# A change to a kernel

A Trainium2 kernel in Tile. Each change is traced through the code before it is run; then its result is given, and at the end why.

## The inputs

From the reference program:

~~~python
D_MODEL = 1024
BATCH = 1
SEQ = 256
DEPTH = 1
N_MIXERS = 2
ATT_HEADS = 8
ATT_HEAD_DIM = D_MODEL // ATT_HEADS
MOBA_BLOCK = 256
MOBA_TOPK = 3
MOBA_QUERY_CHUNK = 32
MLSTM_HEADS = 8
MLSTM_DV = D_MODEL // MLSTM_HEADS
MLSTM_DQK = MLSTM_DV // 2
MLSTM_CHUNK = 64
GATE_SOFTCAP = 15.0
D_FF = 4 * D_MODEL
RMS_EPS = 1e-6
N_ATTN_LAYERS = (DEPTH + N_MIXERS - 1) // N_MIXERS
N_MLSTM_LAYERS = DEPTH // N_MIXERS
DEPTH_2 = 2
N_A_LAYERS = DEPTH_2 // 2
N_B_LAYERS = DEPTH_2 - N_A_LAYERS
HGRN_EXPAND = 128
HGRN_HEADS = D_MODEL // HGRN_EXPAND
HGRN_DK = HGRN_EXPAND
HGRN_DV = D_MODEL // HGRN_HEADS
HGRN_D_KEY = HGRN_HEADS * HGRN_DK
HGRN_D_VAL = HGRN_HEADS * HGRN_DV
HGRN_CHUNK = 64
NSA_HEADS = 16
NSA_KV_HEADS = 4
NSA_GROUP = NSA_HEADS // NSA_KV_HEADS
NSA_HEAD_DIM = D_MODEL // NSA_HEADS
NSA_Q_WIDTH = NSA_HEADS * NSA_HEAD_DIM
N_BRANCH = 3
CMP_BLOCK = 32
CMP_STRIDE = 16
CMP_HIDDEN = 256
SEL_BLOCK = 64
N_SELECT = 16
WINDOW = 512
Q_BLOCK = 128
ROPE_THETA = 10000.0
def setup_inputs(seed=0):
    out = dict(first_inputs(seed))
    for name, value in second_inputs(seed + 1).items():
        if name != "x":
            out[name + "_2"] = value
    return out
def setup_inputs(seed=0):
    import zlib
    import numpy as np
    out = dict(_drawn_inputs(seed))
    spreads = {}
    factors = {'ada_b_2': 3.36,
     'norm_mix_2': 8.0,
     'norm_ffn_2': 8.0,
     'hgrn_out_norm_2': 8.0,
     'kv_ada_b_2': 8.0,
     'kv_norm_2': 28.311,
     'nsa_k_norm_2': 28.271,
     'cmp_pos_2': 34.426,
     'nsa_q_norm_2': 28.24}
    for name, (base, spread) in spreads.items():
        noise = np.random.default_rng([zlib.crc32(name.encode()), seed]).standard_normal(out[name].shape)
        drawn = base * np.exp(spread * noise) if base else spread * noise
        out[name] = __import__('jax').numpy.asarray(drawn.astype(out[name].dtype))
    for name, factor in factors.items():
        out[name] = (out[name] * factor).astype(out[name].dtype)
    return out
~~~

## The kernel

This version passes the check below. Parts that the changes do not touch are left out, as marked.

~~~python
import math
from contextlib import ExitStack
import numpy as np
import concourse.bass as bass
import concourse.tile as tile
from concourse import mybir
from concourse._compat import with_exitstack
F32 = mybir.dt.float32
F32R = mybir.dt.float32r
AF = mybir.ActivationFunctionType
ALU = mybir.AluOpType
AX = mybir.AxisListType
P = 128
T = 256
D = 1024
KB = D // P
EPS = 1e-6
NEG = -1e30
LEVELS = (1, 2, 4, 8, 16, 32, 64)
ORDER = np.concatenate([np.arange(P), np.arange(T - 1, P - 1, -1)])
TX = T + 2
SIGMOID, LN_EXP, SILU = 2, 6, 18
VECTORS = ("norm_mix_pre", "norm_mix_post", "norm_ffn_pre", "norm_ffn_post", "norm_mix_2_0", "norm_mix_2_1",
           "norm_ffn_2_0", "norm_ffn_2_1", "kv_norm_2", "hgrn_out_norm_2", "c_2")
COLS, at = {}, 0
for name, n in ([(v, 1 if v == "hgrn_out_norm_2" else KB) for v in VECTORS] + [(f"pos{i}", 16) for i in range(2)]
                + [(f"k_norm{i}", 1) for i in range(3)] + [("q_norm", 1)]
                + [(f"ada_b_2_{l}", 24) for l in range(4)] + [("kv_ada_b_2", 16)]):
    COLS[name] = at, n
    at += n
def layout(inputs):
    a = {k: np.asarray(v) for k, v in inputs.items() if k not in _SKIP}
    a["x"] = a["x"][0].T.reshape(KB, P, T).transpose(1, 0, 2)[:, :, ORDER]
    v = {n: a.pop(n).reshape(-1, P) for n in VECTORS if n in a}
    for n in ("norm_mix_2", "norm_ffn_2", "ada_b_2"):
        for l, row in enumerate(a.pop(n)):
            v[f"{n}_{l}"] = row.reshape(-1, P)
    v["kv_ada_b_2"] = a.pop("kv_ada_b_2").reshape(-1, P)
    for i, pos in enumerate(a.pop("cmp_pos_2")):
        v[f"pos{i}"] = pos.reshape(16, P)
    for i, k in enumerate(a.pop("nsa_k_norm_2")):
        v[f"k_norm{i}"] = np.concatenate([k, k])[None]
    q = a.pop("nsa_q_norm_2").reshape(-1)
    v["q_norm"] = np.concatenate([q, q])[None]
    for n in ("ada_w_2", "kv_ada_w_2"):
        w = a[n].swapaxes(-1, -2)
        a[n] = w.reshape(*w.shape[:-2], -1, P, D)
    a["cols"] = np.concatenate([v[n] for n in COLS]).T
    return a
def constants():
    c = {}
    c["k_ident"] = np.eye(P, dtype=np.float32)
    p = np.arange(P)[:, None]
    s = ORDER[None, :]
    d0 = np.where(p >= s[:, :P], p - s[:, :P], 1e30)
    p = ORDER[P:, None]
    d1 = np.where(p >= s, p - s, 1e30)
    c["k_dist"] = np.concatenate([d0, d1], axis=1).astype(np.float32)
    j = np.arange(P)[:, None]
    t = np.arange(P)[None, :]
    msk = []
    for half in LEVELS[1:]:
        blk = 2 * half
        msk.append((j // blk == t // blk) & (j % blk // half != t % blk // half))
    c["k_pairs"] = np.concatenate(msk + [j < t, j > t], axis=1).astype(np.float32)
    c["k_causal"] = np.concatenate([np.where(m, 0.0, NEG) for m in (t <= j, t >= j)], axis=1).astype(np.float32)
    mean64 = ((j // 64 == t // 64) / 64.0).astype(np.float32)
    ind = np.where((t[:, :32] < 2) & (j // 64 == t[:, :32]), 1 / 64.0, 0.0).astype(np.float32)
    rot = np.zeros((P, P), np.float32)
    for m_ in range(P):
        rot[m_ + 32 if m_ % 64 < 32 else m_ - 32, m_] = -1.0 if m_ % 64 < 32 else 1.0
    inv = (1.0 / (np.float32(10000.0) ** (np.arange(0, 64, 2, dtype=np.float32) / np.float32(64)))).astype(np.float32)
    ang = ORDER.astype(np.float32)[:, None] * inv[None, :]
    cos = np.tile(np.cos(ang).T, (4, 1)).astype(np.float32)
    sin = np.tile(np.sin(ang).T, (4, 1)).astype(np.float32)
    tq = ORDER.reshape(2, P).T[:, :, None]
    cc = np.arange(16)[None, None, :]
    ok = (16 * cc + 31 <= tq) & (cc < 15)
    cm = np.where(ok, 0.0, NEG)
    c["k_nsa"] = np.concatenate(
        [mean64, rot, cos, sin, ind, cm.reshape(P, 32), ok.any(-1).reshape(P, 2)], axis=1).astype(np.float32)
    sel = np.zeros((P, 8, 64), np.float32)
    for i in range(8):
        for u in range(2):
            for c_ in range(15):
                sel[u * 64 + i // 2 * 16 + c_, i, 32 * (i % 2) + 16 * u + c_] = 1.0
    c["k_place"] = sel.reshape(P, 8 * 64)
    return c
class Kern:
    def __init__(self, ctx, tc, a):
        self.ctx, self.tc, self.nc, self.a = ctx, tc, tc.nc, a
        self.n = 0
        e = ctx.enter_context
        self.cpool = e(tc.tile_pool(name="cpool", bufs=1))
        self.apool = e(tc.tile_pool(name="apool", bufs=1))
        self.wpool = e(tc.tile_pool(name="wpool", bufs=3))
        self.spool = e(tc.tile_pool(name="spool", bufs=2))
        self.psum = e(tc.tile_pool(name="psum", bufs=4, space=bass.MemoryType.PSUM))
        eng = mybir.EngineType
        self.bg = self.ada()
        self.low_on_pool = False
        self.bg_due, self.bg_rate = 0.0, 0.0
        self.tasks = []
        self.stream = self.chunks()
        self.loads, self.ahead, self.room, self.splitting = [], [], 1, None
        self.table, self.table_load, self.table_users = None, None, []
    def nm(self, s):
        self.n += 1
        return f"{s}_{self.n}"
    def const(self, shape, name, dt=F32):
        return self.cpool.tile(shape, dt, tag=name, name=name)
    def b8(self, shape, dt=F32):
        return self.apool.tile(shape, dt, tag="b8", name=self.nm("b8"), bufs=9)
    def t1(self, shape, dt=F32):
        return self.spool.tile(shape, dt, tag="t1", name=self.nm("t1"), bufs=11)
    def t2(self, shape, dt=F32):
        return self.spool.tile(shape, dt, tag="t2", name=self.nm("t2"), bufs=4)
    def pc(self, dt):
        return self.apool.tile([P, 12 * P], dt, tag="pc", name=self.nm("pc"))
    def sm(self, tag, shape, dt=F32, bufs=None):
        return self.spool.tile(shape, dt, tag=tag, name=self.nm(tag), bufs=bufs)
    def mm_ps(self):
        return self.psum.tile([P, 512], F32, tag="mm", name=self.nm("mm"), bufs=3)
    def ax_ps(self):
        return self.psum.tile([P, 512], F32, tag="ax", name=self.nm("ax"), bufs=4)
    def gp_ps(self):
        return self.psum.tile([P, 512], F32, tag="gp", name=self.nm("gp"), bufs=1)
    def after(self, ins, names):
        for name in names:
            self.tc.add_manual_dep(
                ins, name, mybir.DependencyInfo(mybir.DependencyClass.NoSync, mybir.DependencyReason.DATA),
                reason="order")
    def act(self, out, in_, func, **kw):
        self.use(func)
        i = self.nc.scalar.activation(out, in_, func, **kw)
        self.after(i.ins, [self.table_load])
        self.table_users.append(i.ins.name)
        return i
    def use(self, func):
        want = {AF.Silu: SILU, AF.Sigmoid: SIGMOID}.get(func, LN_EXP)
        if want != self.table:
            load = mybir.InstLoadActFuncSet(
                act_func_set_id=want, name=self.nc.get_next_instruction_name(),
                engine=mybir.EngineType.Activation, ins=[], outs=[])
            self.nc.scalar.add_instruction(load)
            self.after(load, self.table_users)
            self.table, self.table_load, self.table_users = want, load.name, []
    def chunks(self):
        a = self.a
        cut = lambda w, c0, n=D: [(w[:, c:c + 256], 256) for c in range(c0, c0 + n, 256)]
        w = a["attn_w_qkv"][0]
        for q, k in zip(cut(w, 0), cut(w, D)):
            yield q
            yield k
        yield from cut(w, 2 * D)
        yield from cut(a["attn_w_o"][0], 0)
        F = 4 * D
        for c in range(0, F + 512, 256):
            if c < F:
                yield a["w_up"][0][:, c:c + 256], 256
            if c >= 512:
                yield a["w_down"][0][c - 512:c - 256, :], D
        w = a["hgrn_w_in_2"][0]
        for c in (0, 512):
            for f in range(2):
                yield from cut(w, f * D + c, 512)
        yield from cut(w, 3 * D)
        yield from cut(w, 2 * D)
        yield from cut(a["hgrn_w_out_2"][0], 0)
        yield from self.ffn_chunks(0)
        w = a["nsa_w_kv_2"]
        for c in (0, 1, 2, 4, 3, 5):
            yield from cut(w, c * 256, 256)
        w = a["nsa_w_q_2"][0]
        yield w[:, D:], 48
        yield from cut(w, 0)
        w = a["nsa_w_out_2"][0]
        for k in (0, 512):
            for c in (0, 512):
                yield w[k:k + 512, c:c + 512], 512
        yield from self.ffn_chunks(1)
    def ffn_chunks(self, l):
        w, F = self.a["ffn_w_in_2"][l], self.a["ffn_w_out_2"].shape[1]
        for c in range(0, F + 256, 256):
            if c < F:
                yield w[:, c:c + 256], 256
                yield w[:, F + c:F + c + 256], 256
            if c:
                yield self.a["ffn_w_out_2"][l][c - 256:c, :], D
    def plan(self, step=None):
        if self.loads:
            parts = []
            if self.splitting:
                self.finish(self.splitting)
                self.fetch()
            task = self.parts(*self.loads.pop(0), parts, step)
            next(task)
            self.splitting = task
            self.ahead.append((parts, task))
            self.spawn(task)
    def weights(self):
        if not self.ahead:
            self.plan()
        parts, task = self.ahead.pop(0)
        self.finish(task)
        self.room = 2
        return parts
    def two_weights(self):
        ws = [self.weights(), self.weights()]
        self.room = 1
        return ws
    def fetch(self, pieces=1, between=None):
        nxt = next(self.stream, None)
        if nxt:
            src, cols = nxt
            raw = self.wpool.tile([P, src.shape[0] // P, cols], F32, tag="wraw", name=self.nm("wraw"), bufs=2)
            src, n = src.rearrange("(k p) c -> p k c", p=P), raw.shape[1] // pieces
            for k in range(0, raw.shape[1], n):
                self.nc.sync.dma_start(raw[:, k:k + n, :], src[:, k:k + n, :])
                if between:
                    between(k)
            self.loads.append((raw, cols))
    def parts(self, raw, cols, parts, step=None):
        nc = self.nc
        kb = raw.shape[1]
        step = step or min(kb, max(1, 1024 // cols))
        last = None
        def low(out, x, y):
            if self.low_on_pool:
                nc.gpsimd.tensor_tensor(out, x, y, op=ALU.subtract)
            else:
                self.low = nc.vector.tensor_tensor(out, x, y, op=ALU.subtract).ins.name
        for k in range(0, kb, step):
            hi = self.wpool.tile([P, step, cols], F32R, tag="whi", name=self.nm("whi"), bufs=6)
            lo = self.wpool.tile([P, step, cols], F32R, tag="wlo", name=self.nm("wlo"), bufs=6)
            if last:
                low(*last)
            nc.scalar.copy(hi, raw[:, k:k + step, :])
            last = lo, raw[:, k:k + step, :], hi
            parts += [(hi[:, i, :], lo[:, i, :]) for i in range(step)]
            yield
        low(*last)
    def side(self, shape):
        return self.sm("sc", [P] + shape, bufs=4)
    def spawn(self, task):
        self.tasks.append(task)
    def advance(self, task):
        if task in self.tasks and next(task, self) is self:
            self.tasks.remove(task)
    def finish(self, task):
        for _ in task:
            pass
        if task in self.tasks:
            self.tasks.remove(task)
    def tick(self):
        for t in list(self.tasks):
            self.advance(t)
        if len(self.ahead) < self.room:
            self.plan()
        self.bg_due += self.bg_rate
        while self.bg_due >= 1:
            self.bg_due -= 1
            next(self.bg, None)
    def drain(self, tasks=None):
        while any(t in self.tasks for t in (tasks or self.tasks)):
            self.tick()
    def mm3(self, ps, w, a, start, stop):
        mm = self.nc.tensor.matmul
        mm(ps, w[0], a[0], start=start, stop=False)
        mm(ps, w[0], a[1], start=False, stop=False)
        mm(ps, w[1], a[0], start=False, stop=stop)
    def proj_t(self, w, a, c0, ps, m=P, ks=range(KB)):
        for k in ks:
            hi, lo = w[k]
            self.mm3(ps, (hi[:, c0:c0 + m], lo[:, c0:c0 + m]),
                     (a[0][:, k, :], a[1][:, k, :]), k == 0, k == len(w) - 1)
    def opening(self, tiles, a, step=None):
        for k in range(KB):
            if step:
                step(k)
            for w, c0, ps in tiles:
                self.proj_t(w, a, c0, ps, ks=[k])
    def proj_n(self, w, a, tt, ps):
        sl = slice(tt * P, tt * P + P)
        for k, wk in enumerate(w):
            self.mm3(ps, (a[0][:, k, sl], a[1][:, k, sl]), wk, k == 0, k == len(w) - 1)
    def split(self, src, hi, lo):
        self.nc.scalar.copy(hi, src)
        yield
        self.nc.vector.tensor_tensor(lo, src, hi, op=ALU.subtract)
# ... lines 291 to 295 left out
        def load_x(k):
            nc.sync.dma_start(self.xT[:, k:k + 2, :], a["x"][:, k:k + 2, :])
# ... lines 298 to 314 left out
    def vcol(self, name):
        at, n = COLS[name]
        return self.cols[:, at:at + n]
    def rstd_act(self, ps, n=T, scale=1.0):
        p = ps.shape[0]
        r, h = self.t1([p, n]), self.t1([p, n])
        self.act(r, ps, AF.Ln, scale=scale, bias=self.eps[:p])
        self.act(r, r, AF.Exp, scale=-0.5)
        self.nc.scalar.activation(h, ps, AF.Identity, scale=-0.5 * scale, bias=self.neps[:p])
        return r, h
    def rstd_dve(self, rh, out=None):
        nc = self.nc
        r, h = rh
        t = self.t1(list(r.shape))
        nc.vector.tensor_tensor(t, r, r, op=ALU.mult)
        nc.vector.tensor_tensor(t, t, h, op=ALU.mult)
        out = r if out is None else out
        nc.vector.scalar_tensor_tensor(out, t, 1.5, r, op0=ALU.add, op1=ALU.mult)
        return out
    def operand(self, gain, shift, r, hi, lo):
        nc = self.nc
        for k in range(KB):
            t = self.t1([P, T])
            nc.vector.scalar_tensor_tensor(t, self.xT[:, k, :], gain[:, k:k + 1], r, op0=ALU.mult, op1=ALU.mult)
            nc.scalar.activation(hi[:, k, :], t, AF.Identity, bias=shift[:, k:k + 1])
            yield
            nc.vector.scalar_tensor_tensor(lo[:, k, :], t, shift[:, k:k + 1], hi[:, k, :],
                                           op0=ALU.add, op1=ALU.subtract)
    def post_norm(self, u, sums, entry):
        nc = self.nc
        sums.sum(KB)
        r = self.rstd_dve(self.rstd_act(sums.ps[:, :T]))
        for k in range(KB):
            x = self.xT[:, k, :]
            nc.vector.tensor_tensor(u[:, k, :], u[:, k, :], r, op=ALU.mult)
            nc.vector.tensor_tensor(x, x, u[:, k, :], op=ALU.add)
            entry.block(k)
        entry.rest()
        self.entry = entry
    def residual(self, k, y, gate, entry=None):
        self.nc.vector.scalar_tensor_tensor(self.xT[:, k, :], y, gate[:, k:k + 1], self.xT[:, k, :],
                                            op0=ALU.mult, op1=ALU.add)
        if entry:
            entry.block(k)
    def acc(self, n=4):
        banks = [self.ax_ps() for _ in range(n)]
        for b in banks:
            self.nc.tensor.matmul(b, self.zeros, self.zeros[:, :1].to_broadcast([1, 512]), start=True, stop=False, skip_group_check=True)
        return [banks[m // 2][:, (m % 2) * T:(m % 2 + 1) * T] for m in range(2 * n)]
    def out_proj(self, o, gate, late, entry):
        for j in range(4):
            w = self.weights()
            pss = []
            for i in range(2):
                pss.append(self.mm_ps())
                self.proj_t(w, o, i * P, pss[i][:, :T], ks=range(KB - len(late) if j == 0 else KB))
                if j:
# ... lines 372 to 381 left out
    def ada(self):
# ... lines 383 to 400 left out
        def load(w):
            raw = self.wpool.tile([P, D], F32, tag="araw", name=self.nm("araw"), bufs=2)
            nc.sync.dma_start(raw, w)
            return raw
# ... lines 405 to 420 left out
    def mod(self, name, gain):
        while name not in self.mods:
            next(self.bg, None)
            self.tick()
        m = self.mods[name]
        g = self.const([P, KB], self.nm("gain"))
        self.nc.vector.scalar_tensor_tensor(g, m[:, KB:2 * KB], 1.0, self.vcol(gain), op0=ALU.add, op1=ALU.mult)
        return g, m[:, :KB], m[:, 2 * KB:]
    def sigmoid(self, out, x, t):
        nc = self.nc
        nc.scalar.activation(t, x, AF.Abs)
        self.act(t, t, AF.Exp, scale=-1.0)
        self.act(t, t, AF.Ln, bias=self.one[:t.shape[0]])
        yield
        nc.vector.scalar_tensor_tensor(t, x, 0.0, t, op0=ALU.min, op1=ALU.subtract)
        self.act(out, t, AF.Exp)
        yield
    def moba(self):
        nc, a = self.nc, self.a
        H = 8
# ... lines 441 to 451 left out
        tiles = [(ws[j], i * P, (self.ax_ps if j and i else self.mm_ps)()[:, :T]) for j in range(2) for i in range(2)]
# ... lines 453 to 455 left out
        pT2 = [self.b8([P, H // 2, 3 * P]) for _ in range(2)]
        def attend(hd, q, k):
            s = self.ax_ps()
            nc.tensor.matmul(s[:, :P], q[:, :P], k[:, :P], start=True, stop=True)
            nc.tensor.matmul(s[:, P:3 * P], q[:, P:], k, start=True, stop=True)
            sc = self.sm("sc", [P, 3 * P], bufs=4)
            nc.vector.scalar_tensor_tensor(sc, dist, -(2.0 ** -(hd + 1)), s[:, :3 * P], op0=ALU.mult, op1=ALU.add)
            mx = self.sm("mx", [P, 2])
            rs = self.sm("rs", [P, 2])
            cut = (slice(0, P), slice(P, 3 * P))
            for tt, sl in enumerate(cut):
                nc.vector.tensor_reduce(mx[:, tt:tt + 1], sc[:, sl], axis=AX.X, op=ALU.max, negate=True)
                self.act(sc[:, sl], sc[:, sl], AF.Exp, bias=mx[:, tt:tt + 1], accum_out=rs[:, tt:tt + 1])
            yield
            nc.vector.reciprocal(rs, rs)
            for tt, sl in enumerate(cut):
                nc.vector.tensor_scalar(sc[:, sl], sc[:, sl], rs[:, tt:tt + 1], None, op0=ALU.mult)
            yield
            pt = self.ax_ps()
            for b in range(3):
                nc.tensor.transpose(pt[:, b * P:(b + 1) * P], sc[:, b * P:(b + 1) * P], self.ident)
            nc.scalar.copy(pT2[hd // 4][:, hd % 4, :], pt[:, :3 * P])
        for j in range(4):
            w = self.weights() if j else ws[0]
            qs = []
            for i in range(2):
# ... lines 482 to 484 left out
                else:
                    ps = tiles[i][2]
                qs.append(self.t1([P, T]))
                nc.vector.scalar_tensor_tensor(qs[i], ps, P ** -0.5, r, op0=ALU.mult, op1=ALU.mult)
                self.tick()
# ... lines 490 to 505 left out
            if j == 1:
                self.bg_rate = 0.8
        ohi, olo = self.b8([P, KB, TX], F32R)[:, :, :T], self.b8([P, KB, TX], F32R)[:, :, :T]
        def apply(hd, v):
            o = self.ax_ps()
            pT = pT2[hd // 4][:, hd % 4, :]
            vs = slice(hd % 2 * P, hd % 2 * P + P)
            nc.tensor.matmul(o[:, :T], v[:, 0, vs], pT[:, :T], start=True, stop=False)
            nc.tensor.matmul(o[:, P:T], v[:, 1, vs], pT[:, T:], start=False, stop=True)
            yield from self.split(o[:, :T], ohi[:, hd, :], olo[:, hd, :])
        late = []
        for j in range(4):
# ... lines 518 to 528 left out
        mm = nc.tensor.matmul
        def part(u, w, i, ks):
            sl = slice(i * P, (i + 1) * P)
            for k in ks:
                hi, lo = w[k]
                mm(u, hi[:, sl], ohi[:, k, :], stop=False, **kw)
                mm(u, hi[:, sl], olo[:, k, :], stop=False, **kw)
                mm(u, lo[:, sl], ohi[:, k, :], stop=(k == KB - 1), **kw)
# ... lines 537 to 539 left out
            self.proj_t(w, (ohi, olo), i * P, pss[i][:, :T], ks=range(KB - 2))
        self.drain(late)
        for i in range(2):
            self.proj_t(w, (ohi, olo), i * P, pss[i][:, :T], ks=range(KB - 2, KB))
        u = [ps[:, :T] for ps in pss] + self.acc(3)
        sums, us, gain = Sums(self, nc.vector), self.b8([P, KB, TX])[:, :, :T], self.vcol("norm_mix_post")
        for j in range(4):
            if j:
                w = self.weights()
            for i in range(2):
                if j:
                    part(u[2 * j + i], w, i, range(KB))
                if j:
                    self.tick()
            for k in (2 * j, 2 * j + 1):
                sums.add(u[k])
                nc.scalar.activation(us[:, k, :], u[k], AF.Copy, scale=gain[:, k:k + 1])
                sums.sum(k - 1)
        self.post_norm(us, sums, Entry(self, self.vcol("norm_ffn_pre")))
    def ffn_down(self, acc, hid, sums=None):
        *hid, task = hid
        self.drain([task])
        w = self.weights()
        mm = self.nc.tensor.matmul
        kw = dict(start=False, skip_group_check=True)
        last = sums is not None
        for m in range(KB):
            sl = slice(m * P, (m + 1) * P)
            for k, (hi, lo) in enumerate(w):
                mm(acc[m], hi[:, sl], hid[0][:, k, :], stop=False, **kw)
                mm(acc[m], hi[:, sl], hid[1][:, k, :], stop=False, **kw)
                mm(acc[m], lo[:, sl], hid[0][:, k, :], stop=last and k == len(w) - 1, **kw)
            if last and m % 2:
                sums(m - 1)
                sums(m)
            if m % 4 == 3 and not last:
                self.tick()
    def mlp(self):
        nc, a = self.nc, self.a
        self.bg_rate = 0.7
        entry, r2, acc, pend = self.entry, None, None, []
        def hidden(ps, hi, lo):
            t = self.t1([P, T])
            nc.scalar.activation(t, ps, AF.Relu)
            nc.scalar.activation(t, t, AF.Square)
            yield
            nc.vector.tensor_tensor(t, t, r2, op=ALU.mult)
            yield
            yield from self.split(t, hi, lo)
        ws = self.two_weights()
        tiles = [(w, i * P, self.ax_ps()[:, :T]) for w in ws for i in range(2)]
        self.opening(tiles, entry.hT)
        for j in range(16):
            w = ws[j] if j < 2 else self.weights()
            if j % 2 == 0:
                pair = self.b8([P, 2, 2, 2, T], F32R)
            hi, lo = pair[:, j % 2, 0], pair[:, j % 2, 1]
            for i in range(2):
                if j < 2:
                    ps = tiles[2 * j + i][2]
                else:
                    ps = self.mm_ps()[:, :T]
                    self.proj_t(w, entry.hT, i * P, ps)
                if r2 is None:
                    r = entry.rstd()
                    r2 = r[:, :T]
                    nc.vector.tensor_tensor(r2, r2, r2, op=ALU.mult)
                task = hidden(ps, hi[:, i, :], lo[:, i, :])
                next(task)
                self.tick()
                self.spawn(task)
            pend.append((hi, lo, task))
            if len(pend) > 2:
                acc = acc or self.acc()
                self.ffn_down(acc, pend.pop(0))
        gain, shift, self.gate = self.mod("ada_b_2_0", "norm_mix_2_0")
        self.ffn_down(acc, pend.pop(0))
        sums, us, post = Sums(self, nc.vector), self.b8([P, KB, TX])[:, :, :T], self.vcol("norm_ffn_post")
        entry = Entry(self, gain, shift)
        def done(m):
            sums.add(acc[m])
            nc.scalar.activation(us[:, m, :], acc[m], AF.Copy, scale=post[:, m:m + 1])
            sums.sum(m - 1)
        self.ffn_down(acc, pend.pop(0), done)
        self.post_norm(us, sums, entry)
        self.m2 = gain, shift
    def hgrn(self):
        nc, a = self.nc, self.a
        mm = nc.tensor.matmul
        H = 8
        self.bg_rate = 0.0
        entry, (gain, shift), gate = self.entry, self.m2, self.gate
        r = None
        pairs = self.const([P, 8, P], "pairs", mybir.dt.uint8)
        for l in (0, 4):
            raw = self.side([4, P])
            nc.sync.dma_start(raw, a["k_pairs"][:, l * P:(l + 4) * P].rearrange("p (l t) -> p l t", l=4))
            nc.gpsimd.tensor_copy(pairs[:, l:l + 4], raw)
        def scaled(w, i):
            nonlocal r
            if tiles:
                ps = tiles.pop(0)[2]
            else:
                ps = self.mm_ps()[:, :TX]
                self.proj_t(w, entry.h, i * P, ps)
            r = r or entry.rstd()
            t = self.t1([P, TX])
            nc.vector.tensor_tensor(t, ps, r, op=ALU.mult)
            return t
        ws = self.two_weights()
        tiles = [(w, i * P, self.ax_ps()[:, :TX]) for w in ws for i in range(2)]
        self.opening(tiles, entry.h)
        def silu(out, j):
            w = ws.pop(0) if ws else self.weights()
            for i in range(2):
                t = scaled(w, i)
                src = t[:, :T].rearrange("p (b t) -> p b t", b=2) if len(out.shape) > 3 else t[:, :T]
                self.act(out[:, j, :, i, :] if len(out.shape) > 3 else out[:, 2 * j + i, :], src, AF.Silu,
                         bias=t[:, T:T + 1])
                self.tick()
        q8, k8, tot8 = (self.b8([P, 4, 2, 2, P]) for _ in range(3))
        S8 = [self.b8([P, 4, 3, P]) for _ in range(2)]
        def view(x, at, *dims):
            return bass.AP(tensor=x.tensor, offset=x.offset + at, ap=[list(x.ap[0])] + [[d, n] for d, n in dims])
        def scan(j, f):
            k, q, f, tot = (x.rearrange("p b h t -> p (b h t)") for x in (k8[:, j], q8[:, j], f, tot8[:, j]))
            S = S8[j // 2][:, 2 * (j % 2):2 * (j % 2) + 2]
            ps = self.ax_ps()
            for h in range(2):
                for tt in range(2):
                    sl = slice((2 * tt + h) * P, (2 * tt + h + 1) * P)
                    mm(ps[:, h * T + tt * P:h * T + (tt + 1) * P], k[:, sl], q[:, sl], start=True, stop=True)
            nc.vector.tensor_tensor(S[:, :, 0:2, :], ps.rearrange("p (h b t) -> p h b t", h=2, b=2),
                                    self.ident[:, None, None, :].to_broadcast([P, 2, 2, P]), op=ALU.mult)
            nc.vector.tensor_tensor(q, q, f, op=ALU.mult)
            yield
            at = 0
            both = self.sm("both", [P, 2, P])
            for l, half in enumerate(LEVELS):
                n, F = P // half, T // half
                pairs_of = lambda x, at: view(x, at, (2 * half, n), (T + half, 2), (1, half))
                keys = pairs_of(k, 0)
                X = self.t1([P, T])
                nc.scalar.copy(X.rearrange("p (n u t) -> p n u t", u=2, t=half), keys)
                yield
                ps = self.ax_ps()
                for h in range(2):
                    sl = slice(h * P, (h + 1) * P)
                    mm(ps[:, sl].rearrange("p (n u t) -> p n u t", u=2, t=half), X[:, sl],
                       view(q, T + h * P, (2 * half, n // 2), (half - T, 2), (1, half)), start=True, stop=True)
                p3 = ps[:, :T].rearrange("p (h t) -> p h t", h=2)
                if l == 0:
                    nc.scalar.copy(both, p3)
                else:
                    nc.vector.copy_predicated(both, pairs[:, l - 1, None, :].to_broadcast([P, 2, P]), p3)
                nc.vector.tensor_tensor(keys, keys, view(f, 1, (2, n), (F - 1, 2), (0, half)), op=ALU.mult)
                queries = view(q, T, (2 * half, n), (half - T, 2), (1, half))
                nc.vector.tensor_tensor(queries, queries, view(f, F + 1, (2, n), (-F - 1, 2), (0, half)), op=ALU.mult)
                if half < 64:
                    m = tot[:, at:at + F]
                    nc.vector.tensor_tensor(m, f[:, 0:2 * F:2], f[:, 1:2 * F:2], op=ALU.mult)
                    f, at = m, at + F
                yield
            nc.vector.copy_predicated(S[:, :, 0:2, :], pairs[:, None, 6:8, :].to_broadcast([P, 2, 2, P]),
                                      both[:, :, None, :].to_broadcast([P, 2, 2, P]))
            ps = self.ax_ps()
            for h in range(2):
                mm(ps[:, h * P:(h + 1) * P], k[:, h * P:(h + 1) * P], q[:, T + h * P:T + (h + 1) * P],
                   start=True, stop=True)
            nc.scalar.copy(S[:, :, 2, :], ps[:, :T].rearrange("p (h t) -> p h t", h=2))
        for j0 in (0, 2):
            for j in (j0, j0 + 1):
                silu(q8, j)
            for j in (j0, j0 + 1):
                w = self.weights()
                f = self.t2([P, 2, 2, P])
                for i in range(2):
                    t = scaled(w, i)
                    t3 = t[:, :T].rearrange("p (b t) -> p b t", b=2)
                    ng = self.sm("ng", [P, 1])
                    nc.vector.tensor_scalar(ng, t[:, T:T + 1], -1.0, None, op0=ALU.mult)
                    self.act(f[:, :, i, :], t3, AF.Sigmoid, bias=t[:, T:T + 1])
                    self.act(k8[:, j, :, i, :], t3, AF.Sigmoid, scale=-1.0, bias=ng)
                    self.tick()
                self.spawn(scan(j, f))
        sg = self.b8([P, H, T])
        hn = self.b8([P, KB, TX], F32R)[:, :, :T], self.b8([P, KB, TX], F32R)[:, :, :T]
        normed = self.operand(gain, shift, r[:, :T], *hn)
        self.spawn(normed)
        for j in range(4):
            silu(sg, j)
        self.finish(normed)
        ohi, olo = self.b8([P, KB, TX], F32R)[:, :, :T], self.b8([P, KB, TX], F32R)[:, :, :T]
        def finish(hd, v):
            S = S8[hd // 4][:, hd % 4]
            ps = self.ax_ps()
            vs = slice(hd % 2 * P, hd % 2 * P + P)
            mm(ps[:, :P], S[:, 0, :], v[:, 0, vs], start=True, stop=True)
            mm(ps[:, P:T], S[:, 2, :], v[:, 0, vs], start=True, stop=False)
            mm(ps[:, P:T], S[:, 1, :], v[:, 1, vs], start=False, stop=True)
            t, ms = self.t1([P, T]), self.sm("ms2", [P, 2])
            cut = [slice(tt * P, (tt + 1) * P) for tt in range(2)]
            for tt, sl in enumerate(cut):
                nc.scalar.activation(t[:, sl], ps[:, sl], AF.Square, accum_out=ms[:, tt:tt + 1])
            rh = self.rstd_act(ms, 2, scale=1.0 / P)
            yield
            rh = self.rstd_dve(rh)
            for tt, sl in enumerate(cut):
                nc.scalar.activation(t[:, sl], ps[:, sl], AF.Copy, scale=rh[:, tt:tt + 1])
            yield
            o = self.ax_ps()[:, :T]
            for sl in cut:
                nc.tensor.transpose(o[:, sl], t[:, sl], self.ident)
            t = self.t1([P, T])
            nc.vector.scalar_tensor_tensor(t, o, self.vcol("hgrn_out_norm_2"), sg[:, hd, :], op0=ALU.mult, op1=ALU.mult)
            yield
            yield from self.split(t, ohi[:, hd, :], olo[:, hd, :])
        tasks = []
        for j in range(4):
            w = self.weights()
            v = self.t2([P, 2, T])
            for tt in range(2):
                ps = self.mm_ps()
                self.proj_n(w, hn, tt, ps[:, :256])
                nc.scalar.copy(v[:, tt, :], ps[:, :256])
                self.tick()
            for i in range(2):
                tasks.append(finish(2 * j + i, v))
                self.spawn(tasks[-1])
        self.drain(tasks[:4])
        fgain, fshift, self.gate = self.mod("ada_b_2_1", "norm_ffn_2_0")
        self.entry = Entry(self, fgain, fshift)
        self.out_proj((ohi, olo), gate, tasks[4:], self.entry)
    def ffn(self, l, rate, following):
        nc, a = self.nc, self.a
        F = a["ffn_w_out_2"].shape[1]
        entry, gate = self.entry, self.gate
        self.bg_rate = rate
        acc, pend, r = None, None, None
        ws = self.two_weights()
        tiles = [(w, i * P, self.ax_ps()[:, :TX]) for w in ws for i in range(2)]
        self.opening(tiles, entry.h)
        def scaled(w, i):
            nonlocal r
            if tiles:
                ps = tiles.pop(0)[2]
            else:
                ps = self.mm_ps()[:, :TX]
                self.proj_t(w, entry.h, i * P, ps)
            r = r or entry.rstd()
            t = self.t1([P, TX])
            nc.vector.tensor_tensor(t, ps, r, op=ALU.mult)
            return t
        for c0 in range(0, F, 256):
            hi = self.t2([P, 2, T], F32R)
            lo = self.t2([P, 2, T], F32R)
            gated = []
            w = ws.pop(0) if ws else self.weights()
            for i in range(2):
                t = scaled(w, i)
                self.act(t[:, :T], t[:, :T], AF.Silu, bias=t[:, T:T + 1])
                gated.append(t)
                self.tick()
            w = ws.pop(0) if ws else self.weights()
            for i, g in enumerate(gated):
                t = scaled(w, i)
                nc.vector.scalar_tensor_tensor(g[:, :T], t[:, :T], t[:, T:T + 1], g[:, :T], op0=ALU.add, op1=ALU.mult)
                self.tick()
                task = self.split(g[:, :T], hi[:, i, :], lo[:, i, :])
                self.spawn(task)
            if pend:
                acc = acc or self.acc()
                self.ffn_down(acc, pend)
            pend = (hi, lo, task)
        self.drain([task])
        entry = following()
        self.ffn_down(acc, pend, lambda m: self.residual(m, acc[m], gate, entry))
        if entry:
            entry.rest()
        self.entry = entry
    def ffn0(self):
        def following():
            self.m3 = self.mod("ada_b_2_2", "norm_mix_2_1")
            gain, shift, _ = self.mod("kv_ada_b_2", "kv_norm_2")
            return Entry(self, gain, shift)
        self.ffn(0, 0.7, following)
    def ffn1(self):
        self.low_on_pool = False
        self.ffn(1, 0.0, lambda: None)
    def rope(self, n, out):
        nc = self.nc
        ps = self.mm_ps()
        nc.tensor.matmul(ps[:, :T], self.rot, n, start=True, stop=True)
        t0, t1 = self.t1([P, T]), self.t1([P, T])
        nc.gpsimd.tensor_tensor(t0, n, self.cos, op=ALU.mult)
        nc.vector.tensor_tensor(t1, ps[:, :T], self.sin, op=ALU.mult)
        nc.vector.tensor_tensor(out, t0, t1, op=ALU.add)
    def nsa(self):
        nc, a = self.nc, self.a
        mm = nc.tensor.matmul
        BF = mybir.dt.bfloat16
        pc = self.pc(F32)
        n = a["k_nsa"].shape[1]
        nc.sync.dma_start(pc[:, :n], a["k_nsa"])
        self.mean64, self.rot = pc[:, :P], pc[:, P:2 * P]
        self.cos, self.sin = pc[:, T:2 * T], pc[:, 2 * T:3 * T]
        ind = pc[:, 6 * P:6 * P + 2]
        cmask = pc[:, 6 * P + 32:n]
        w2 = pc[:, 1024:1280].rearrange("p (i k d) -> p i k d", i=2, k=2)
        kbd = pc[:, 1280:1408].rearrange("p (j u c) -> p j u c", j=4, u=2)
        gates = pc[:, 1408:1504].rearrange("p (t b h) -> p t b h", t=2, b=3)
        causal = self.const([P, 2, P], "causal", BF)
        raw = self.side([2, P])
# ... lines 853 to 860 left out
        gain, shift, gate = self.m3
        self.bg_rate = 0.0
        entry = self.entry
        r = None
        def scaled(w, h, c0, m=P):
            nonlocal r
            if tiles:
                ps = tiles.pop(0)[2]
            else:
                ps = self.mm_ps()
                self.proj_t(w, h, c0, ps[:m, :TX], m=m)
            r = r or entry.rstd()
            t = self.t1([P, TX])
            nc.vector.tensor_tensor(t[:m], ps[:m, :TX], r[:m], op=ALU.mult)
            return t
        z = []
        w = self.weights()
        tiles = [(w, i * P, self.mm_ps()[:, :TX]) for i in range(2)]
        self.opening(tiles, entry.h)
        for i in range(2):
# ... lines 881 to 902 left out
            for n in (1, 0):
                nc.vector.tensor_tensor(v3(zi[n]), v3(zi[0]),
                                        pos[:, None, 8 * n:8 * n + 8].to_broadcast([P, 64, 8]), op=ALU.add)
            z.append(zi)
        kz = [self.b8([P, 2, 2, 2, T], F32R) for _ in range(2)]
        vzv = self.b8([P, 2, D])
# ... lines 909 to 911 left out
        def key(t, br, b):
# ... lines 913 to 925 left out
            yield
            yield from self.split(kr, parts[:, 0, :], parts[:, 1, :])
            yield
            for u in range(2):
                for v in range(2):
                    nc.scalar.copy(kz[b][64 * v:64 * v + 64, u, :, br, :], parts[64 * u:64 * u + 64])
        def value(t, br, b):
            nc.scalar.activation(t[:, :T], t[:, :T], AF.Identity, bias=t[:, T:T + 1])
            yield
            ps = self.ax_ps()
            for tt in range(2):
                nc.tensor.transpose(ps[:, tt * P:(tt + 1) * P], t[:, tt * P:(tt + 1) * P], self.ident)
            nc.scalar.copy(vv[:, br, :, b * P:(b + 1) * P], ps[:, :T].rearrange("p (t c) -> p t c", t=2))
        def gating(t):
            t0, t1 = self.t1([48, T]), self.t1([48, T])
            nc.scalar.activation(t0, t[:48, :T], AF.Identity, bias=t[:48, T:T + 1])
            yield from self.sigmoid(t1, t0, t[:48, :T])
            ps = self.ax_ps()
            for tt in range(2):
                nc.tensor.transpose(ps[:, tt * 48:(tt + 1) * 48], t1[:, tt * P:(tt + 1) * P], self.ident[:48, :48])
            nc.vector.tensor_copy(gates, ps[:, :96].rearrange("p (t b h) -> p t b h", t=2, b=3))
        def step(task):
            next(task)
            self.tick()
            self.spawn(task)
# ... lines 951 to 954 left out
        for br in range(2):
            w = self.weights()
            for b in range(2):
                step(value(scaled(w, entry.h, b * P), br, b))
        self.finish(blocks)
        h = query_entry.h
        step(gating(scaled(self.weights(), h, 0, 48)))
# ... lines 962 to 984 left out
        def group(g, bank):
# ... lines 986 to 990 left out
            s = self.t1([P, 2, 4, 16])
            yield from self.nsa_cmp(s, bank, rq, cmask, gates, g)
            yield
            yield
# ... lines 995 to 1000 left out
        pts = {}
        def head(hd):
            i, u = hd // 2, hd % 2
            while i // 2 not in rqs:
                yield
            e = yield from self.nsa_scores(qr[i // 4][:, i % 4, u, :], kz[i // 4][:, i // 2 % 2], causal, identb, gates,
                                           rqs[i // 2][:, :, 2 * (i % 2) + u], hd)
            yield
            if u == 0:
# ... lines 1010 to 1017 left out
            yield
            while i // 2 not in pcts:
                yield
            pt = pts.pop(i)
# ... lines 1022 to 1024 left out
            for br in range(2):
                for kt in range(2):
                    for u in range(2):
                        ou = slice(64 * u, 64 * u + 64)
                        mm(o[ou, kt * P:], vv[:, br, kt, i // 2 * 64:i // 2 * 64 + 64],
                           pt[:, u, br, 2 * P * kt:2 * P + P * kt], start=False,
                           stop=(br == 1 and kt == 1), tile_position=(0, 64 * u), skip_group_check=True)
            yield from self.split(o, ohi[:, i, :], olo[:, i, :])
            done.append(i)
        done, heads = [], 0
        def queries(i, w):
            nonlocal bank
            if i % 2 == 0:
                bank = self.gp_ps()
            step(query(i, scaled(w, h, i % 2 * P), bank))
            if i % 2:
                self.spawn(group(i // 2, bank))
        def more(n):
            nonlocal heads
            for _ in range(min(n, 16 - heads)):
                self.spawn(head(heads))
                heads += 1
        bank = None
        self.bg_rate = 0.5
        for j in range(4):
            w = self.weights()
# ... lines 1051 to 1053 left out
        def blocks(k0, w, c, pss, ks):
            for i, ps in enumerate(pss):
                for k in ks:
                    sl = slice((c + i) % 4 * P, (c + i) % 4 * P + P)
                    hi, lo = w[k]
                    self.mm3(ps[:, :T], (hi[:, sl], lo[:, sl]), (ohi[:, k0 + k, :], olo[:, k0 + k, :]), k == 0, k == 3)
        def first():
            while len(done) < 4:
                yield
            for c in range(8):
                if c % 4 == 0:
                    w = self.weights()
                ps = self.mm_ps()
                blocks(0, w, c, [ps], range(4))
                self.residual(c, ps[:, :T], gate)
                yield
        part = first()
        going = True
        while going or heads < 16:
            more(1)
            self.tick()
            going = next(part, self) is not self
        w = self.weights()
        pss = [self.mm_ps() for _ in range(2)]
        while len(done) < 7:
            self.tick()
        blocks(4, w, 0, pss, range(3))
        while len(done) < 8:
            self.tick()
        fgain, fshift, self.gate = self.mod("ada_b_2_3", "norm_ffn_2_1")
# ... lines 1084 to 1097 left out
    def compress(self, z, w2, kbd, vz):
        nc, a = self.nc, self.a
        mm = nc.tensor.matmul
        def load(c):
            w1 = self.side([2, 256])
            nc.sync.dma_start(w1, a["cmp_w1_2"][c // 8][c % 8 * T:(c % 8 + 1) * T, :]
                              .rearrange("(k p) c -> p k c", p=P))
            return w1
        ahead = [load(c) for c in range(3)]
        hid = self.gp_ps()
        for i in range(2):
            while len(z) == i:
                yield
            for c in range(8):
                w1 = ahead.pop(0)
                if 8 * i + c < 13:
                    ahead.append(load(8 * i + c + 3))
                n = c // 4
                st = z[i][n][:, 8 * n:8 * n + 512].rearrange("p (r e) -> p r e", e=8)
# ... lines 1117 to 1121 left out
        t0, t1 = self.t1([P, T]), self.t1([P, T])
        yield from self.sigmoid(t1, hid[:, :T], t0)
        nc.vector.tensor_tensor(t0, t1, hid[:, :T], op=ALU.mult)
        yield
# ... lines 1126 to 1161 left out
        for i0 in range(0, 8, 4):
# ... lines 1163 to 1165 left out
            nc.scalar.copy(vz[:64, i0:i0 + 4, :], ps[:64].rearrange("p (i m) -> p i m", i=4))
    def nsa_scores(self, qr, kz, causal, identb, gates, rq, hd):
        nc = self.nc
        mm = nc.tensor.matmul
# ... lines 1170 to 1172 left out
        for tt in range(2):
            n = P * (tt + 1)
            ps = self.ax_ps()
            s = ps[:, :2 * n].rearrange("p (b s) -> p b s", b=2)
            ss.append(s)
            for part in range(2):
                mm(s, qr[:, tt * P:(tt + 1) * P], kz[:, part, :, :n], start=(part == 0), stop=False)
# ... lines 1180 to 1188 left out
        nc.vector.reciprocal(rs, rs)
        nc.vector.tensor_tensor(rs, rs, gates[:, :, 1:3, hd], op=ALU.mult)
        for tt in range(2):
            for br in range(2):
                x = e[:, br, P * tt:P * tt + P * (tt + 1)]
                nc.vector.tensor_scalar(x, x, rs[:, tt, br:br + 1], None, op0=ALU.mult)
        return e
    def nsa_cmp(self, s, bank, rq, cmask, gates, g):
        nc = self.nc
        m = cmask[:, :32].rearrange("p (t c) -> p t c", t=2)
# ... lines 1199 to 1208 left out
        for tt in range(2):
            nc.vector.scalar_tensor_tensor(rs[:, tt, :], rs[:, tt, :], cmask[:, 32 + tt:33 + tt],
                                           gates[:, tt, 0, 4 * g:4 * g + 4], op0=ALU.mult, op1=ALU.mult)
        nc.vector.tensor_tensor(s, s, rs[:, :, :, None].to_broadcast([P, 2, 4, 16]), op=ALU.mult)
        yield
    def store(self):
        for k in range(0, KB, 2):
            self.nc.sync.dma_start(self.a["out"][:, k:k + 2, :], self.xT[:, k:k + 2, :])
class Sums:
    HEAD = 6
    def __init__(self, K, engine):
        self.K, self.engine, self.sq, self.ps, self.done = K, engine, [], None, 0
    def add(self, src):
        nc, n = self.K.nc, len(self.sq)
        sq = self.K.sm("sqsum", [P, T], bufs=1) if n == 0 else self.K.t1([P, T])
        nc.scalar.activation(sq, src, AF.Square)
        self.sq.append(sq)
        if 0 < n < self.HEAD:
            self.engine.tensor_tensor(self.sq[0], self.sq[0], sq, op=ALU.add)
    def sum(self, n):
        for k in range(self.done, n):
            if k >= self.HEAD - 1:
                if k == self.HEAD - 1:
                    self.ps = self.K.gp_ps()
                sq = self.sq[0 if k == self.HEAD - 1 else k]
                self.K.nc.tensor.matmul(self.ps[:, :T], self.K.ones, sq, start=(k == self.HEAD - 1), stop=(k == KB - 1))
        self.done = max(self.done, n)
class Entry:
    def __init__(self, K, gain, shift=None, squares=True, engine=None):
        self.K, self.gain = K, gain
        nc = K.nc
        self.h = hi, lo = K.b8([P, KB, TX], F32R), K.b8([P, KB, TX], F32R)
        self.hT = hi[:, :, :T], lo[:, :, :T]
        if shift is not None:
            nc.vector.tensor_copy(hi[:, :, T], shift)
            nc.vector.tensor_tensor(lo[:, :, T], shift, hi[:, :, T], op=ALU.subtract)
            for t in (hi, lo):
                nc.vector.tensor_scalar(t[:, :, T + 1], shift, 0.0, None, op0=ALU.mult)
        self.sums = Sums(K, engine or nc.gpsimd) if squares else None
        self.last = self.r = None
    def block(self, k):
        nc, x, g = self.K.nc, self.K.xT[:, k, :], self.gain[:, k:k + 1]
        nc.scalar.activation(self.h[0][:, k, :T], x, AF.Copy, scale=g)
        self.rest()
        self.last = k
    def rest(self):
        if self.last is None:
            return
        k, self.last = self.last, None
        nc, x, g = self.K.nc, self.K.xT[:, k, :], self.gain[:, k:k + 1]
        hi, lo = self.h
        nc.vector.scalar_tensor_tensor(lo[:, k, :T], x, g, hi[:, k, :T], op0=ALU.mult, op1=ALU.subtract)
        if self.sums:
            self.sums.add(x)
    def blocks(self):
        for k in range(KB):
            self.block(k)
            yield
        self.rest()
    def rstd(self):
        if self.r is None:
            self.sums.sum(KB)
            self.r = self.K.sm("keep", [P, TX], bufs=1)
            self.K.nc.vector.memset(self.r[:, T:], 1.0)
            self.K.rstd_dve(self.K.rstd_act(self.sums.ps[:, :T]), self.r[:, :T])
        return self.r
@with_exitstack
def body(ctx: ExitStack, tc: tile.TileContext, a: dict, stop=None):
    K = Kern(ctx, tc, a)
    nc = tc.nc
    for name in ("moba", "mlp", "hgrn", "ffn0", "nsa", "ffn1"):
        getattr(K, name)()
        if stop == name:
            break
    K.store()
_SKIP = ("mlstm_w_in", "mlstm_b_gates", "mlstm_norm_h", "mlstm_w_out", "hgrn_lower_bounds_2")
def kernel(**inputs):
    import concourse.bacc as _bacc
    from concourse.bass_utils import run_bass_kernel_spmd as _run
    nc = _bacc.Bacc("TRN2", target_bir_lowering=False, num_devices=1)
    arrays, args = {}, {}
    for name, v in {**layout(inputs), **constants()}.items():
        v = np.ascontiguousarray(v)
        arrays[f"in_{name}_dram"] = v
        args[name] = nc.dram_tensor(f"in_{name}_dram", v.shape, mybir.dt.from_np(v.dtype), kind="ExternalInput").ap()
    args["out"] = nc.dram_tensor("out_0_dram", (P, KB, T), F32, kind="ExternalOutput").ap()
# ... lines 1295 to 1300 left out
~~~

## The check

Each version is built for the chip and then run in the instruction-level simulator with its race detector on. The run must end, and the outputs must be finite and agree with the reference within bounds. A version can fail by a data race, a semaphore race, a deadlock, NaN or inf, wrong values, a read of memory that it has not written, or a refusal by the build. The simulator fills memory that was never written with NaN and refuses most reads of bytes that still belong to an earlier tile. Tile gives a tile its slot at its first write; tiles of one tag take their slots in the order in which the code first writes them, while other ready work may be reordered; a deadlock over slots is found when the kernel is built.

## Change 1, to the kernel above

~~~diff
--- before.py
+++ after.py
@@ -87,6 +87,7 @@
     c["k_place"] = sel.reshape(P, 8 * 64)
     return c
 class Kern:
+    HGRN = ((1, 0), (1, 1), (1, 2), (0, 0), (0, 1), (0, 2), (1, 3), (0, 3))
     def __init__(self, ctx, tc, a):
         self.ctx, self.tc, self.nc, self.a = ctx, tc, tc.nc, a
         self.n = 0
@@ -164,8 +165,8 @@
         for c in (0, 512):
             for f in range(2):
                 yield from cut(w, f * D + c, 512)
-        yield from cut(w, 3 * D)
-        yield from cut(w, 2 * D)
+        for g, j in self.HGRN:
+            yield from cut(w, (2 + g) * D + j * 256, 256)
         yield from cut(a["hgrn_w_out_2"][0], 0)
         yield from self.ffn_chunks(0)
         w = a["nsa_w_kv_2"]
@@ -726,9 +727,6 @@
         hn = self.b8([P, KB, TX], F32R)[:, :, :T], self.b8([P, KB, TX], F32R)[:, :, :T]
         normed = self.operand(gain, shift, r[:, :T], *hn)
         self.spawn(normed)
-        for j in range(4):
-            silu(sg, j)
-        self.finish(normed)
         ohi, olo = self.b8([P, KB, TX], F32R)[:, :, :T], self.b8([P, KB, TX], F32R)[:, :, :T]
         def finish(hd, v):
             S = S8[hd // 4][:, hd % 4]
@@ -750,12 +748,19 @@
             o = self.ax_ps()[:, :T]
             for sl in cut:
                 nc.tensor.transpose(o[:, sl], t[:, sl], self.ident)
+            while hd // 2 not in gates:
+                yield
             t = self.t1([P, T])
             nc.vector.scalar_tensor_tensor(t, o, self.vcol("hgrn_out_norm_2"), sg[:, hd, :], op0=ALU.mult, op1=ALU.mult)
             yield
             yield from self.split(t, ohi[:, hd, :], olo[:, hd, :])
-        tasks = []
-        for j in range(4):
+        tasks, gates = [], []
+        for g, j in self.HGRN:
+            if g:
+                silu(sg, j)
+                gates.append(j)
+                continue
+            self.finish(normed)
             w = self.weights()
             v = self.t2([P, 2, T])
             for tt in range(2):
~~~

### Trace

1. The diff, in order.
 - `HGRN` is a class tuple of eight (g, j) pairs: three gate columns, three value columns, the last gate, the last value.
 - `chunks` now yields weight chunk `(2 + g) * D + j * 256` per pair. It touches tag `wraw` and the split tags.
 - The four `silu(sg, j)` calls and `self.finish(normed)` leave their place before `finish` is defined.
 - `finish` waits on `while hd // 2 not in gates` before it reads `sg`.
 - The value loop becomes a loop over `HGRN` and calls `self.finish(normed)` only on a value entry. This moves the order of tags `b8`, `t1`, `mm`, `ax` and the count of ticks.

2. Weight order. The old stream gave 3D (gates), then 2D (values). In the new one g=1 gives 3D + 256j and g=0 gives 2D + 256j. `cut(w, c, 256)` yields one chunk per pair. The consumer walks the same tuple: `silu` takes `self.weights()` once (`ws` was emptied by the first two `silu(q8, ...)` calls) and the value branch takes it once. Eight chunks meet eight uses, each under its own columns.

3. Names. `gates` is bound by `tasks, gates = [], []` before any `finish` task is spawned, so the closure finds it. `self.finish` is the method and `finish` the local generator, so they do not clash. `silu` uses `scaled`, and `tiles` is empty by then. A second `self.finish(normed)` on an exhausted generator does nothing.

4. Gate wait. Head hd reads `sg[:, hd, :]`, written by `silu(sg, hd // 2)`; `gates.append(j)` follows that call. Heads 0 to 5 find 0, 1, 2 already there. Heads 6 and 7 are spawned after (1,3). So the `sg` read always follows its write in code order.

5. Tick counts. A tick advances every task once. In `scan` there is one yield before the levels and two per level for seven levels: 15 yields, hence 16 nexts. `S[:, :, 2, :]` is written only in the 16th, after the loop. `scan(2, f)` is spawned at the end of j=2, and j=3 then ticks twice, so it has 2 nexts; `scan(3, f)` has 0. `weights`, `plan` and `self.finish(normed)` do not tick, and with `self.bg_rate = 0.0` the background generator is not advanced.

6. Old order: 8 gate ticks, then 2 per value chunk. Heads 4 and 5 are spawned after tick 14, when `scan(2)` has 2 + 14 = 16 nexts and is complete. Heads 6 and 7 are spawned after tick 16, when `scan(3)` has 16. The old order meets both counts with nothing to spare.

7. New order: (1,0), (1,1), (1,2) reach tick 6; (0,0) tick 8; (0,1) tick 10; (0,2) tick 12, where heads 4 and 5 are spawned. Does `scan(2)` end before they start? At tick 13, in (1,3), it takes next 15. Later in the same tick `finish(4, v)` runs `mm(ps[:, P:T], S[:, 2, :], v[:, 0, vs], ...)` on `S8[1][:, 0]`. The only writer, `nc.scalar.copy(S[:, :, 2, :], ...)`, comes at tick 14. The read thus precedes the write in the traced program, so no dependency can supply the value. That is a read of unwritten bytes, if the build gets as far as a run.

8. Tag `b8`, `bufs=9`. First writes in code order within this block: entry hi and lo (2), `q8`, `k8`, `tot8`, `S8[0]`, `S8[1]` (7), `sg` (8; the activation precedes the tick), hn hi (9, tick 1), hn lo (10, tick 2). Which of the nine can free a slot for hn lo?
 - Entry hi and lo: in the old code, after the fourth `silu(sg, ...)` projection, which is before any value projection. Now `scaled` still reads `entry.h` in (1,3), after three value chunks.
 - `q8`, `k8`: read in the 16th next of `scan(3)`, at tick 16.
 - `tot8`: level 6 reads it as `f` in the second part of that level. Level l has its second part in next 3 + 2l, so next 15, tick 15.
 - `S8` and `sg`: read by `finish`, after the values.
 - hn hi: read by `proj_n`.

9. Can `scan(3)` run ahead to free `tot8` while hn lo waits? Its matmuls do not read hn, and ready work may be reordered, so the slot rule on its PSUM tag decides. Each second part calls `ps = self.ax_ps()`, tag `ax`. Heads 0 and 1 are spawned after tick 8. At tick 9 the task list has `scan(2)`, `scan(3)`, then `finish(0)` and `finish(1)`, whose first act is `ps = self.ax_ps()` and a matmul on `v`. `scan(3)` takes `ax` tiles for level 3 at tick 9 (before them), and for levels 4, 5, 6 at ticks 11, 13, 15 (after them). Tiles of one tag are first written in code order, so the level 4 tile cannot be written before the tile of `finish(0)`.

10. Closing the chain: the `finish(0)` matmul needs `v`; `v` is copied from `self.proj_n(w, hn, tt, ...)`; `mm3` there reads `a[1]`, hn lo; hn lo needs a tenth slot; the `tot8` slot needs levels 4 to 6 of `scan(3)`; those need `ax` tiles behind `finish(0)`. The other way out, `entry.h`, needs the (1,3) projection. Its `mm_ps()` tiles follow the six of (0,0) to (0,2) on tag `mm`, which need hn lo to finish, and `mm` has three slots. Both exits lead back to hn lo, so this is a cycle.

11. Is the old order free of it? There all sg projections precede the value projections on tag `mm`, and `finish(0)` takes its `ax` tile only at tick 11. Entry hi and lo are released by the eight sg projections, which need no hn. The operand temporaries held while lo waits are at most 8 of the 11 `t1` slots, which leaves 3 for `scaled` and `scan`. hn lo gets a slot and everything moves.

12. Remaining places. `t2` with 4 slots holds `v` for three or four chunks, each released by its matmuls in `finish`, so it adds no earlier stop. ohi and olo are first written after hn and only lengthen the queue. The left-out lines of `out_proj` and `ada` do not enter this span.

13. Two faults stand. Reading `S[:, 2, :]` before its write would show as unwritten data in the simulator. The cycle through the tenth `b8` tile and the ordered `ax` and `mm` tiles holds on every schedule and is met while the kernel is built, before anything runs. The forecast is a slot deadlock at build, with the unwritten read behind it.

Verdict before the run: it deadlocks (chance of passing: 3 in 100).

### Result

The version deadlocked.

~~~text
DeadlockException: Deadlock detected!
Tile sc_1298_8485 (needed by I-8486, InstDMACopy from kernel.py::1108) is waiting for a slot of tag 'sc' of pool 'spool' (bufs=4); all of that tag's slots are held by sc_1293_8474, sc_1294_8476, sc_1295_8478, sc_1297_8481.
Tile keep_921_5963 (needed by I-5964, InstMemset from kernel.py::1277) is waiting for a slot of tag 'keep' of pool 'spool' (bufs=1); all of that tag's slots are held by keep_578_4026.
Tile araw_934_5997 (needed by I-5998, InstDMACopy from kernel.py::404) is waiting for a slot of tag 'araw' of pool 'wpool' (bufs=2); all of that tag's slots are held by araw_537_3746, araw_929_5983.
Tile b8_687_4591 (needed by I-4697, InstTensorScalarPtr from kernel.py::342) is waiting for a slot of tag 'b8' of pool 'apool' (bufs=9); all of that tag's slots are held by b8_539_3750, b8_540_3751, b8_572_4017, b8_573_4018, b8_574_4019, b8_575_4020, b8_576_4021, b8_685_4589, b8_686_4590.
Tile mm_781_5102 (needed by I-5103, InstMatmult from kernel.py::270) is waiting for a slot of tag 'mm' of pool 'psum' (bufs=3); all of that tag's slots are held by mm_751_4937, mm_758_4989, mm_765_5029.
Tile whi_779_5099 (needed by I-5101, InstTensorCopy from kernel.py::239) is waiting for a slot of tag 'whi' of pool 'wpool' (bufs=6); all of that tag's slots are held by whi_718_4768, whi_727_4811, whi_737_4877, whi_746_4923, whi_756_4986, whi_762_5024.
Tile wraw_806_5226 (needed by I-5227, InstDMACopy from kernel.py::220) is waiting for a slot of tag 'wraw' of pool 'wpool' (bufs=2); all of that tag's slots are held by wraw_755_4984, wraw_778_5097.
If the tiles on a line above must be live at the same time, raise bufs= for their tag or give some of them another tag.
  line 1300, in kernel: with tile.TileContext(nc) as tc:
~~~

## Trying a fix

Steps 8 to 10 found it: b8_687 is hn lo, its nine holders run from b8_539 and b8_540, entry hi and lo, through b8_574, `tot8`, to b8_686, hn hi. A repair must supply that slot, and also the ordering of step 7, which stays behind it.

~~~diff
--- before.py
+++ after.py
@@ -659,10 +659,12 @@
                          bias=t[:, T:T + 1])
                 self.tick()
-        q8, k8, tot8 = (self.b8([P, 4, 2, 2, P]) for _ in range(3))
+        q8, k8 = (self.b8([P, 4, 2, 2, P]) for _ in range(2))
+        scans = []
         S8 = [self.b8([P, 4, 3, P]) for _ in range(2)]
         def view(x, at, *dims):
             return bass.AP(tensor=x.tensor, offset=x.offset + at, ap=[list(x.ap[0])] + [[d, n] for d, n in dims])
         def scan(j, f):
-            k, q, f, tot = (x.rearrange("p b h t -> p (b h t)") for x in (k8[:, j], q8[:, j], f, tot8[:, j]))
+            tot = self.side([2, 2, P])
+            k, q, f, tot = (x.rearrange("p b h t -> p (b h t)") for x in (k8[:, j], q8[:, j], f, tot))
             S = S8[j // 2][:, 2 * (j % 2):2 * (j % 2) + 2]
             ps = self.ax_ps()
@@ -723,5 +725,6 @@
                     self.act(k8[:, j, :, i, :], t3, AF.Sigmoid, scale=-1.0, bias=ng)
                     self.tick()
-                self.spawn(scan(j, f))
+                scans.append(scan(j, f))
+                self.spawn(scans[-1])
         sg = self.b8([P, H, T])
         hn = self.b8([P, KB, TX], F32R)[:, :, :T], self.b8([P, KB, TX], F32R)[:, :, :T]
@@ -730,4 +733,6 @@
         ohi, olo = self.b8([P, KB, TX], F32R)[:, :, :T], self.b8([P, KB, TX], F32R)[:, :, :T]
         def finish(hd, v):
+            while scans[hd // 2] in self.tasks:
+                yield
             S = S8[hd // 4][:, hd % 4]
             ps = self.ax_ps()
~~~

The scan products move to four `sc` tiles of 512 floats, a size and count that tag already has, so hn lo becomes the ninth `b8` tile. ohi and olo then wait only for entry hi and lo, which the (1,3) projections free without needing them. Heads 4 and 5 start at tick 14, after `scan(2)` leaves the task list. No space is added. The remaining risk is `t1` pressure from blocked heads and the left-out lines of `out_proj`. Chance of passing: 84 in 100.

The patched version passed the check.

The run confirms the patch, which cures the slot cycle and orders the `S` read; it was not run on a chip, and its two repairs, the freed slot and the wait, were not tested apart. Heads 4 and 5 start one tick later than change 1 had them, and `sc` loads in `nsa` can now wait for the scan products. "wait only for entry hi and lo" is false: the slots of `q8` and `k8` serve too after `scan(3)`. The `out_proj` risk was a guess at left-out lines.

## Why change 1 failed

One rule from the check's statement decides it, together with the nine slots of `b8` and the three of `mm`: tiles of one tag are first written in code order. Before the change, all four `silu(sg, j)` calls preceded the value projections, so entry hi and lo came free without hn lo. Their eight ticks also let each `scan` write `S[:, :, 2, :]` before its heads read it.

On a chip. The build stops while the instructions are being ordered, so no program exists and nothing reaches a chip.

The trace in hindsight. The forecast was right, and steps 8 to 10 decided it. Step 8 puts `tot8` before `S8[0]`, but `scan` first writes `S` in its first next and `tot8` in its third; the count of nine stands. Step 6's "nothing to spare" misses one tick: a head first runs in the tick after its spawn, behind `scan` in the task list.

Step 13 says that the early read would show as unwritten data. Slots of `b8` are reused, so the simulator may instead refuse it as a read of bytes that still belong to an earlier tile.

The `ax` order in step 9 rests on the stated tag rule; no printed line shows it. The second fault, `finish(4)` reading `S[:, 2, :]` one tick before its write, never showed in a run. The patched version lacks it: each head yields until its `scan` has left `self.tasks`, which for heads 4 and 5 is in tick 14.

To carry over. When a change moves consumers of a new tile ahead of the last readers of an old one in a full tag, list that tag's slots in first-write order and check that some holder can be released without the tile that is waiting. Where generators advance by ticks, recount which writes precede each moved read.
